# Two adaptive-norm layers: gated causal convolution, decayed retention, output projection, gated residual

A Trainium2 kernel in raw Bass, and a series of changes to it. Each change is traced through the code, then its result is given.

The kernel streams weight chunks through staging slots, splits each into a high and a low part on the Scalar and Vector engines, and multiplies them on the Tensor engine into two alternating PSUM tensors, `Z[0]` and `Z[1]`. Each `Z` holds two token tiles of 512 fp32 columns, so each tile fills one 2 KiB bank. In the output projection of a layer, four blocks of 512 columns are finished one after another: `square` on the Scalar engine sums the squares of a tile into `ssq`, and `gated` on the Vector engine multiplies the tile by the gate row into `og`. For layer 0, `cross` and `og_square` sum products of `og`, so that `x_variance` can form the next layer's norm before `x_new` has finished updating `xt`. Ordering between engines, and between most dependent instructions of one engine, is by counted semaphores.

## The inputs

The reference program's inputs, by name, type and shape:

~~~text
x: float32 [1, 256, 2048]
c: float32 [1, 2048]
positions: int32 [1, 256]
norm_pre: float32 [2, 2048]
norm_post: float32 [2, 2048]
w_ada: float32 [2, 2048, 6144]
b_ada: float32 [2, 6144]
w_in: float32 [2, 2048, 14336]
conv_w: float32 [2, 3, 2048]
gn_gain: float32 [2, 2048]
w_out: float32 [2, 4096, 2048]
~~~

## The kernel

This version passes the check below. Parts that the changes do not touch are left out, as marked.

~~~python
import math
from collections import namedtuple
from contextlib import ExitStack
from itertools import chain
import numpy as np
import concourse.bass as bass
from concourse import mybir
F32 = mybir.dt.float32
F32R = mybir.dt.float32r
I32 = mybir.dt.int32
ALU = mybir.AluOpType
ACT = mybir.ActivationFunctionType
P = 128
D = 2048
S = 256
LAYERS = 2
KT = D // P
NT = S // P
W_CONV = 2048
HEADS = 8
DK, DV = 128, 256
HALF = DK // 2
W_QK = HEADS * DK
CONV_K = 3
EPS = 1e-6
COL_GB, COL_GC, COL_U, COL_G = 0, W_CONV, 2 * W_CONV, 3 * W_CONV
COL_Q = 4 * W_CONV
COL_V = COL_Q + 2 * W_QK
COL_GR = COL_V + HEADS * DV
BLK = 512
TILES = BLK // P
CK = 4
GROUPS = KT // CK
TURNS = 4
NB = D // BLK
OUT_CH = 2 * D // (CK * P)
SLOTS = 4
RING = 4
COL = 32
QK, VV, GR, GC, UU, GG, GB = range(7)
BLOCKS = 7
BLOCK_COL = {VV: COL_V, GR: COL_GR, GC: COL_GC, UU: COL_U, GG: COL_G, GB: COL_GB}
OUT_ORDER = (0, 1, 2, 4, 5, 6, 7, 3)
PRM_B, PRM_PRE, PRM_GN, PRM_C, PRM_CW = 0, 96, 128, 160, 176
PRM = 272
FRONT_GROUPS = ((0, 2), (2, 2), (4, 4), (8, 4), (12, 4))
LAST_GROUP = len(FRONT_GROUPS) - 1
EARLY, EARLY_AFTER = (QK, VV, GR), 1
Chunk = namedtuple("Chunk", "out l j b g q first last k0 halves")
def chunk_table():
# ... lines 51 to 59 left out
    for l in range(LAYERS):
# ... lines 61 to 66 left out
        for nb in range(NB):
            for w in range(OUT_CH):
                table.append(Chunk(True, l, nb, 0, w, q, w == 0, w == OUT_CH - 1, CK * OUT_ORDER[w], 2))
            q += 1
    return table
CH = chunk_table()
AT_IN = {(c.l, c.j, c.b, c.g): n for n, c in enumerate(CH) if not c.out}
AT_OUT = {(c.l, c.j, c.g): n for n, c in enumerate(CH) if c.out}
FRONT = len(FRONT_GROUPS) * BLOCKS + len(EARLY)
HALVES = [sum(c.halves for c in CH[:n]) for n in range(len(CH) + 1)]
SPILL = 2
PART_NO, FIN_NO = {}, {}
for c in CH[:FRONT]:
    if c.g == 0:
        PART_NO[c.j, c.b] = len(PART_NO) + 1
    else:
        FIN_NO[c.g, c.b] = len(FIN_NO) + 1
NEXT = AT_IN[1, 0, 0, 0]
BY_TILES = [(AT_OUT[l, NB - 1, OUT_CH - 2], AT_OUT[l, NB - 1, OUT_CH - 1]) for l in range(LAYERS)] + [(NEXT, NEXT + 1)]
IN_RING = [(n, h) for n, c in enumerate(CH) if n != NEXT for h in range(c.halves)]
RING_NO = {nh: u for u, nh in enumerate(IN_RING)}
UNITS = [(0, g, half, None) for g in range(GROUPS) for half in range(2)]
UNITS += [(1, g, half, i) for i in range(NT) for g in range(2) for half in range(2)]
UNITS += [(1, g, half, None) for g in range(2, GROUPS) for half in range(2)]
UNIT = {u: k for k, u in enumerate(UNITS)}
COLUMNS = [(0, g, None) for g in range(len(FRONT_GROUPS))]
COLUMNS += [(1, g, i) for i in range(NT) for g in range(2)] + [(1, g, None) for g in (2, 3)]
COLUMN = {u: k for k, u in enumerate(COLUMNS)}
FRONT_CHUNKS = [(2 * g + part, kc) for g, (_, tiles) in enumerate(FRONT_GROUPS) for part in range(2)
                for kc in range(tiles)]
FRONT_FIRST = 2 * FRONT_GROUPS[0][1]
FRONT_BLOCKS = 2 * len(FRONT_GROUPS)
FRONT_VECTOR = {k: () for k in range(6)}
FRONT_VECTOR.update({6: (1, 3), 7: (1,), 8: (1, 3), 9: (1,)})
FRONT_LOAD = {2: 2, 4: 2, 7: 2, 9: 2, 11: 2, 14: 2, 15: 1, 16: 1, 17: 1, 18: 1, 19: 2, 20: 2,
              22: 1, 23: 1, 24: 1, 25: 1, 26: 2, 27: 2}
FRONT_USE = {1: ((2, 0), (2, 1)), 3: ((3, 0), (3, 1)), 7: ((4, 0), (4, 1)), 9: ((4, 2), (4, 3)),
# ... lines 104 to 108 left out
FRONT_ROW = {2: 2, 4: 3, 10: 4, 15: 5, 20: 6, 21: 7, 27: 8, 28: 9}
FRONT_SUM = FRONT_ROW
FRONT_MOD = {3: 2, 5: 3, 11: 4, 16: 5, 21: 6, 22: 7, 28: 8, 29: 9}
FRONT_H = {6: 1, 16: 2, 23: 3, 30: 4}
Steps_at = namedtuple("Steps_at", "rope radd trq qkt v scores p inner stats sgr yn mult tr yrhi yrlo"
                      " gcopy cu back tap sg gate ymul trg yhi ylo")
USUAL = Steps_at(rope=5, radd=6, trq=6, qkt=8, v=9, scores=7, p=9, inner=9, stats=11, sgr=13, yn=13, mult=14,
                 tr=14, yrhi=16, yrlo=17, gcopy=17, cu=21, back=22, tap=(22, 24, 25), sg=25, gate=29,
                 ymul=30, trg=30, yhi=32, ylo=33)
FIRST = Steps_at(rope=2, radd=3, trq=4, qkt=6, v=3, scores=6, p=8, inner=9, stats=11, sgr=7, yn=13, mult=13,
                 tr=17, yrhi=19, yrlo=20, gcopy=99, cu=8, back=9, tap=(11, 14, 15), sg=9, gate=10,
                 ymul=17, trg=21, yhi=23, ylo=24)
SECOND = USUAL._replace(gcopy=14, cu=18, back=19, tap=(19, 21, 22), sg=22, gate=26, ymul=27, trg=27, yhi=29, ylo=30)
ALL_TURNS = LAYERS * TURNS
MOST = 112
def base(t):
    return AT_IN[0, 0, 0, LAST_GROUP] if t == 0 else AT_IN[t // TURNS, t % TURNS, 0, 1 if t == 1 else 0]
def steps(t):
    return (FIRST, SECOND)[t] if t < 2 else USUAL
ADA = [(part, g) for g in range(GROUPS) for part in (1, 0)]
ADA_CHUNKS = [[base(t) + s for s in at] for t, at in (
    (1, (11, 12, 15, 16)), (1, (20, 22, 23, 24)), (2, (3, 4, 7, 8)), (2, (12, 15, 16, 17)),
    (2, (20, 21, 23, 26)), (3, (1, 3, 4, 7)), (3, (10, 12, 13, 15)), (3, (18, 20, 21, 23)))]
ADA_SUM = [base(t) + s for t, s in ((1, 18), (1, 24), (2, 10), (2, 18), (2, 27), (3, 8), (3, 16), (3, 24))]
GATE_CHUNKS, GATE_SUM, GATE_AT = (0, 2, 4, 5), 6, 7
def front_loaded(n):
    at = FRONT_FIRST + sum(count for m, count in FRONT_LOAD.items() if m < n)
    return FRONT_CHUNKS[at:at + FRONT_LOAD.get(n, 0)]
def on_vector(k, kc):
    return kc in FRONT_VECTOR[k]
def front_done(k, kc):
    upto = FRONT_CHUNKS[:FRONT_CHUNKS.index((k, kc)) + 1]
    return sum(on_vector(*c) == on_vector(k, kc) for c in upto)
def front_last(k):
    return max(kc for m, kc in FRONT_CHUNKS if m == k and not on_vector(k, kc))
def load_table():
    table = [("front", k, kc) for k, kc in FRONT_CHUNKS[:FRONT_FIRST]]
    for n, c in enumerate(CH):
        table.append(("w", n, 0))
        for m, at in enumerate(ADA_CHUNKS):
            if n in at:
                table.append(("ada", m, at.index(n)))
        if c.out and c.g in GATE_CHUNKS:
            table.append(("gate", NB * c.l + c.j, GATE_CHUNKS.index(c.g)))
        table += [("front", k, kc) for k, kc in front_loaded(n)]
    return table
LOADS = load_table()
RINGS = {True: [what for what in LOADS if what[0] == "front"], False: [what for what in LOADS if what[0] != "front"]}
PLACE = {what: i for ring in RINGS.values() for i, what in enumerate(ring)}
def stage_values():
    out = {}
    for ring in RINGS.values():
        at = [0] * SLOTS
        for i, (kind, n, kc) in enumerate(ring):
            at[i % SLOTS] += 32 if kind == "w" and not CH[n].out and CH[n].b == QK else 16
            out[kind, n, kc] = at[i % SLOTS]
    return out
STAGED = stage_values()
def build(nc, x, c, positions, norm_pre, norm_post, w_ada, b_ada, w_in, conv_w, gn_gain, w_out,
          consts, decay, out):
    ctx = ExitStack()
    with ctx:
        top = [-(-nc.sbuf_base // 64) * 64]
        def place(name, shape, dt=F32, at=None):
            offset = top[0] if at is None else at
            t = nc.alloc_sbuf_tensor_at(name, shape, dt, offset=offset)
            if at is None:
                size = 4
                for n in shape[1:]:
                    size *= n
                top[0] += -(-size // 32) * 32
            return t, offset
        def sb(name, shape, dt=F32):
            return place(name, shape, dt)[0]
        def sem(name):
            return ctx.enter_context(nc.semaphore(name))
# ... lines 185 to 210 left out
        nb4 = sb("nb4", [P, 4])
        ssq = sb("ssq", [P, NT, NB])
        xsq = sb("xsq", [P, NT])
        x_floor = sb("x_floor", [P, NT])
# ... lines 215 to 237 left out
        def wide(t):
            return t[:, :, :].rearrange("p a s -> p (a s)")
        def tok(t):
            return wide(t).rearrange("p (i n) -> p i n", i=NT)
        def psum(name):
            return ctx.enter_context(nc.psum_tensor(name, [P, NT, BLK], F32))
        Z = [psum("Z0"), psum("Z1")]
        A, B = psum("A"), psum("B")
        def four(t):
            return t[:, :, :].rearrange("p a (q s) -> p (a q) s", q=2)
# ... lines 248 to 255 left out
        s_lo = sem("w_lo_done")
        s_pe = sem("half_chunks_multiplied")
        s_z = [sem(f"z_free{i}") for i in range(2)]
        s_tp = sem("params_transposed")
        s_prm = sem("params_copied")
# ... lines 261 to 311 left out
        s_ylo = sem("yconv_split")
        s_o0 = sem("out_first_tile")
        s_sq = sem("o_squared")
        s_og = sem("o_gated")
        s_ogsq = sem("gated_o_squared")
        s_cross = sem("x_times_gated_o_summed")
        s_xn = sem("x_new")
        s_out = sem("out_stored")
# ... lines 320 to 323 left out
            def __init__(self, eng, s):
                self.eng, self.s, self.n = eng, s, 0
            def then(self, ins):
                ins.then_inc(self.s, 1)
                self.n += 1
            def wait(self):
                self.eng.wait_ge(self.s, self.n)
        def slot_of(n):
            return PLACE["w", n, 0] % SLOTS
        def turn_of(n):
            return [t for t in range(ALL_TURNS) if 0 <= n - base(t) < 40]
        def z_free(q):
            return s_z[q % 2], (q - FRONT) // 2 + 1
        def block_no(t, b):
            return CH[AT_IN[t // TURNS, t % TURNS, b, GROUPS - 1]].q
        def taken(t, b):
            if t == 0:
                return {QK: (s_zc, 1), GR: (s_sgr, 1), UU: (s_cu, 1), GG: (s_sg, 1), GB: (s_gate, 1)}[b]
            if t == 1 and b in EARLY:
                return {QK: (s_zc, 2), VV: (s_ev, 1), GR: (s_sgr, 2)}[b]
            return z_free(block_no(t, b))
        def fin(b):
            return FIN_NO[LAST_GROUP, b]
        def front_tile(k, kc):
            i = PLACE["front", k, kc] % SLOTS
            cols = P * FRONT_GROUPS[k // 2][1]
            tile = front_stage[:, i, :, :] if i < SLOTS - 1 else front_last_stage[:, :, :]
            tile = tile.rearrange("p a n -> p (a n)").rearrange("p (a n) -> p a n", n=cols)
            return tile, s_fstage[i], STAGED["front", k, kc]
        def front_rows_of(k, kc):
            rows = CK * CK // FRONT_GROUPS[k // 2][1]
            return rows * kc, rows
        def front_acc(k):
            return acc if k % 2 == 0 else acc2
        def xt_bank(l, g):
            return A if l and g % 2 else B
        def z_of(t, b):
            if t == 1 and b in EARLY:
                return early[EARLY.index(b)][:, :, :]
            return part[:, b, :, :] if t == 0 else Z[block_no(t, b) % 2][:, :, :]
        def z_done(t, b):
            if t == 1 and b in EARLY:
                return z_free(block_no(t, b))
            return s_pe, HALVES[AT_IN[t // TURNS, t % TURNS, b, GROUPS - 1] + 1]
        def gc_buf(t):
            return part[:, GC, :, :] if t == 0 else tok(R3)
        def cu_buf(t):
            return part[:, UU, :, :] if t == 0 else tok(R2)
        def sg_buf(t):
            return part[:, GG, :, :] if t == 0 else tok(R3)
        def gate_buf(t):
            return part[:, GB, :, :] if t == 0 else tok(R2)
        def sgr_buf(t):
            return part[:, GR, :, :] if t == 0 else tok(R2)
        def yn_buf(t):
            return part[:, QK, :, :] if t == 0 else tok(R1)
        def p_buf(t):
            at = part[:, VV, :, :].rearrange("p a s -> p (a s)") if t < 2 else wide(R4)
            return at[:, 0:2 * 3 * P].rearrange("p (h s) -> p h s", h=2)
        def behind_buf(t):
            return behind[t % TURNS] if t else behind_0
        def tap_row(t, k):
            row = taps[t % TURNS][:, k, :] if t % TURNS < TURNS - 1 else v_sb[:, k, :] if k < 2 else acc2[:, :]
            return row.rearrange("p (o f) -> p o f", o=1).broadcast_to([P, NT, BLK])
        def gate_bank(t):
            return four(B if t == 0 else A)
        def w_bufs(n, h):
            if n == NEXT:
                return next_hi[:, h, :, :], next_lo[:, h, :, :]
            u = RING_NO[n, h] % RING
            return w_hi[:, u, :, :], w_lo[:, u, :, :]
        def w_free(n, h):
            if n == NEXT:
                return HALVES[AT_OUT[0, NB - 1, OUT_ORDER.index(GROUPS + 1)] + 1]
            if RING_NO[n, h] < RING:
                return 0
            m, k = IN_RING[RING_NO[n, h] - RING]
            return HALVES[m] + k + 1
        def unit_tiles(half):
            return range(4) if half is None else range(2 * half, 2 * half + 2)
        def tokens(i):
            return slice(0, S) if i is None else slice(i * P, (i + 1) * P)
        def group_units(l, g):
            return max(k for k, u in enumerate(UNITS) if u[0:2] == (l, g)) + 1
        def og_no(l, nb, i):
            if l == 0:
                return NT * nb + i + 1
            return NT * NB + nb + 1
        def tmp_buf(g):
            return (R1, R3)[g % 2]
        @block.sync
        def _(sp):
            def rows_of(w, kc):
                return w[kc * CK * P:(kc + 1) * CK * P, :].rearrange("(a p) n -> p a n", p=P)
            for i in range(NT):
                sp.dma_start(xt[:, i, :], x[0, i * P:(i + 1) * P, :]).then_inc(s_x, 16)
            for what in LOADS:
# ... lines 421 to 423 left out
                if i >= SLOTS:
                    was, m, k = ring[i - SLOTS]
                    if was == "w":
                        sp.wait_ge(s_lo, HALVES[m + 1])
                    elif was == "front":
                        sp.wait_ge(s_fv if on_vector(m, k) else s_front, front_done(m, k))
                    else:
# ... lines 431 to 433 left out
                if kind == "front":
# ... lines 435 to 438 left out
                    sp.dma_start(front_tile(n, kc)[0], src).then_inc(s_fstage[slot], 16)
                elif kind == "ada":
                    part_, g = ADA[n]
                    col = part_ * D + g * BLK
                    sp.dma_start(dst, rows_of(w_ada[1, :, :], kc)[:, :, col:col + BLK]).then_inc(s_stage[slot], 16)
                elif kind == "gate":
                    col = 2 * D + (n % NB) * BLK
                    sp.dma_start(dst, rows_of(w_ada[n // NB, :, :], kc)[:, :, col:col + BLK])\
                        .then_inc(s_stage[slot], 16)
                else:
                    ch = CH[n]
                    if ch.out:
                        src = rows_of(w_out[ch.l, :, :], OUT_ORDER[ch.g])[:, :, ch.j * BLK:(ch.j + 1) * BLK]
# ... lines 452 to 476 left out
        def _(act):
            N = nc.scalar
            def cast(n, h):
                if h == 0:
                    act.wait_ge(s_stage[slot_of(n)], STAGED["w", n, 0])
                if w_free(n, h):
                    act.wait_ge(s_pe, w_free(n, h))
                N.copy(w_bufs(n, h)[0], stage[:, slot_of(n), 2 * h:2 * h + 2, :]).then_inc(s_hi, 1)
            def h_unit(l, g, half, i):
# ... lines 486 to 504 left out
            def h_full(l, k0, tiles):
                for k in range(k0, k0 + tiles, 2):
                    h_unit(l, k // 4, k % 4 // 2, None)
            def x_scaled(g):
                if g == 0:
                    act.wait_ge(s_pow, 1)
                else:
                    act.wait_ge(s_xt, COLUMN[0, g - 1, None] + 1)
                k0, tiles = FRONT_GROUPS[g]
                for i in range(NT):
                    ins = N.activation(v_sb[:, i, 0:P * tiles], xt[:, i, P * k0:P * (k0 + tiles)], ACT.Copy,
                                       scale=rs2[:, NT + i:NT + i + 1])
                ins.then_inc(s_xs, 1)
            def square(l, nb, i):
                if i == 0:
                    act.wait_ge(s_o0, NB * l + nb + 1)
                else:
                    act.wait_ge(s_pe, HALVES[AT_OUT[l, nb, OUT_CH - 1] + 1])
                if l + nb:
                    act.wait_ge(s_sq, 2 * (NB * l + nb - 1) + i + 1)
                zz = Z[CH[AT_OUT[l, nb, 0]].q % 2]
                N.activation(tok(R3)[:, i, :], zz[:, i, :], ACT.Square,
                             accum_out=ssq[:, i, nb:nb + 1]).then_inc(s_sq, 1)
            def squares(l, nb):
                for i in range(NT):
                    square(l, nb, i)
            def og_square(nb, i):
                act.wait_ge(s_og, og_no(0, nb, i))
                if nb + i:
                    act.wait_ge(s_ogsq, NT * nb + i)
                N.activation(wide(R4)[:, 0:BLK], og[:, i, nb * BLK:(nb + 1) * BLK], ACT.Square,
                             accum_out=ogsq[:, i, nb:nb + 1]).then_inc(s_ogsq, 1)
# ... lines 537 to 560 left out
            h_full(0, *FRONT_GROUPS[0])
            for n, ch in enumerate(CH):
                if n:
                    cast(n, 0)
                if 0 <= n - SPILL < FRONT and CH[n - SPILL].g == 0:
                    was = CH[n - SPILL]
                    act.wait_ge(s_pe, HALVES[n - SPILL + 1])
                    N.copy(early[EARLY.index(was.b)][:, :, :] if was.j else part[:, was.b, :, :], Z[was.q % 2][:, :, :])\
                        .then_inc(s_part, 1)
# ... lines 570 to 582 left out
                if ch.out and ch.j == 0 and ch.g == 2:
                    act.wait_ge(s_pe, HALVES[AT_OUT[ch.l, 0, 0]])
                    gate_bias = b_ada[ch.l, 2 * D:3 * D]
                    act.dma_start(rows[:, 0, :], gate_bias.partition_broadcast(P)).then_inc(s_rows, 16)
# ... lines 587 to 678 left out
        def _(dve):
            V = nc.vector
            me = Chain(dve, s_vd)
            def low(n, h):
                hi, lo = w_bufs(n, h)
                dve.wait_ge(s_hi, HALVES[n] + h + 1)
                V.tensor_tensor(lo, stage[:, slot_of(n), 2 * h:2 * h + 2, :], hi.bitcast(F32), ALU.subtract)\
                    .then_inc(s_lo, 1)
            def ada_chunk(what, kc, count):
                i = PLACE[what]
                dve.wait_ge(s_stage[i % SLOTS], STAGED[what])
                if kc == 0:
                    m, g = count // GROUPS, 0
                    dve.wait_ge(s_sum, FRONT_BLOCKS + min(m, len(ADA)))
                    if m > len(ADA):
                        dve.wait_ge(s_gsum, m - len(ADA))
                else:
                    dve.wait_ge(s_adac, count)
                for a in range(CK):
                    k = CK * kc + a
                    w = stage[:, i % SLOTS, a, :]
                    if k == 0:
                        ins = V.tensor_scalar(acc[:, :], w, c_silu[:, k:k + 1], None, ALU.mult)
                    else:
                        ins = V.scalar_tensor_tensor(acc[:, :], w, c_silu[:, k:k + 1], acc[:, :],
                                                     ALU.mult, ALU.add)
                    if a < CK - 1:
                        me.then(ins)
                        me.wait()
                    else:
                        ins.then_inc(s_adac, 1)
            def mods(k, l, part_, k0, tiles, bank):
                dve.wait_ge(s_sum, k + 1)
                cols = slice(part_ * KT + k0, part_ * KT + k0 + tiles)
                me.then(V.tensor_reduce(c_sum[:, 0:tiles], bank[:, 0:P * tiles].rearrange("p (t r) -> p t r", r=P),
                                        mybir.AxisListType.X, ALU.add))
                me.wait()
                V.tensor_tensor(mod[:, l, cols], c_sum[:, 0:tiles],
                                prm[:, PRM_B + 48 * l + cols.start:PRM_B + 48 * l + cols.stop], ALU.add)\
                    .then_inc(s_mod, 1)
            def gains(l, k0, tiles, count):
                dve.wait_ge(s_mod, count)
                V.scalar_tensor_tensor(ga[:, l, k0:k0 + tiles], mod[:, l, KT + k0:KT + k0 + tiles], 1.0,
                                       prm[:, PRM_PRE + KT * l + k0:PRM_PRE + KT * l + k0 + tiles],
                                       ALU.add, ALU.mult).then_inc(s_ga, 1)
            def h_split(l, g, half, i=None):
                k, lo = unit_tiles(half), tokens(i)
                tmp = tmp_buf(g)[:, k.start:k.stop, lo]
                k, hi = slice(4 * g + k.start, 4 * g + k.stop), slice(S + lo.start, S + lo.stop)
                unit = UNIT[l, g, half, i]
                if l:
                    dve.wait_ge(s_tmp, unit + 1)
                    V.tensor_copy(H[:, k, lo], tmp).then_inc(s_hhi, 1)
                dve.wait_ge(s_hhi, unit + 1)
                V.tensor_tensor(H[:, k, hi], tmp, H[:, k, lo].bitcast(F32), ALU.subtract).then_inc(s_h, 1)
            def variance(src, col):
                var = var2[:, col:col + 1]
                me.then(V.tensor_reduce(var, src, mybir.AxisListType.X, ALU.add))
                me.wait()
                V.tensor_scalar(var, var, 1.0 / D, EPS, ALU.mult, ALU.add).then_inc(s_var, 1)
            def diagonal(i):
                V.tensor_scalar(diag[:, i, :], ident[:, 0:P], rs2[:, NT + i:NT + i + 1], None, ALU.mult)\
                    .then_inc(s_diag, 1)
            def gated(l, nb, i):
                zz = Z[CH[AT_OUT[l, nb, 0]].q % 2]
                if i == 0:
                    dve.wait_ge(s_gp, NB * l + nb + 1)
                dve.wait_ge(s_sq, 2 * (NB * l + nb) + i + 1)
                V.tensor_tensor(og[:, i, nb * BLK:(nb + 1) * BLK], zz[:, i, :], wide(R2)[:, 0:BLK], ALU.mult)\
                    .then_inc(s_og if l == 0 or i == 0 else z_free(CH[AT_OUT[l, nb, 0]].q)[0], 1)
            def cross(nb, i):
                cols = slice(nb * BLK, (nb + 1) * BLK)
                dve.wait_ge(s_og, og_no(0, nb, i))
                if i:
                    dve.wait_ge(s_cross, nb + 1)
                elif nb:
                    dve.wait_ge(*z_free(CH[AT_OUT[0, nb - 1, 0]].q))
                V.tensor_tensor_reduce(wide(R4)[:, BLK:2 * BLK], og[:, i, cols], xt[:, i, cols], 2.0, 0.0,
                                       ALU.mult, ALU.add, xog[:, i, nb:nb + 1])\
                    .then_inc(*((s_cross, 1) if i == 0 else (z_free(CH[AT_OUT[0, nb, 0]].q)[0], 1)))
            def x_variance(i):
                sums = [terms[:, i, k:k + 1] for k in range(2)]
                if i == 0:
                    dve.wait_ge(s_cross, NB)
                else:
                    dve.wait_ge(*z_free(CH[AT_OUT[0, NB - 1, 0]].q))
                me.then(V.tensor_reduce(sums[0], xog[:, i, :], mybir.AxisListType.X, ALU.add))
                dve.wait_ge(s_ogsq, NT * (NB - 1) + i + 1)
                me.then(V.tensor_reduce(sums[1], ogsq[:, i, :], mybir.AxisListType.X, ALU.add))
                dve.wait_ge(s_pow, 2 + 2 * i)
                me.wait()
                me.then(V.tensor_scalar(sums[1], sums[1], rs2[:, i:i + 1], sums[0], ALU.mult, ALU.add))
                me.wait()
                me.then(V.tensor_scalar(sums[1], sums[1], rs2[:, i:i + 1], x_floor[:, i:i + 1], ALU.mult, ALU.add))
                me.wait()
                V.tensor_scalar(var2[:, NT + i:NT + i + 1], sums[1], D * EPS, 1.0 / D, ALU.max, ALU.mult).then_inc(s_var, 1)
            def gate_row(l, nb):
                dve.wait_ge(s_rows, 32 * (l + 1))
                dve.wait_ge(s_gsum, NB * l + nb + 1)
                cols = slice(nb * BLK, (nb + 1) * BLK)
                me.then(V.tensor_tensor(wide(R2)[:, 0:BLK], B[:, 0, :], rows[:, 0, cols], ALU.add))
                me.wait()
                V.tensor_tensor(wide(R2)[:, 0:BLK], wide(R2)[:, 0:BLK], rows[:, 1, cols], ALU.mult)\
                    .then_inc(s_gp, 1)
            def o_end(l, i):
                dve.wait_ge(s_sq, 2 * (NB * l + NB - 1) + i + 1)
                variance(ssq[:, i, :], i)
                gated(l, NB - 1, i)
            def x_new(l, i, piece):
                if piece == 0:
                    dve.wait_ge(s_pow, 2 + 2 * i if l == 0 else 6 + i)
                    if i == 0 or l == 0:
                        dve.wait_ge(s_og, og_no(l, NB - 1, i))
                    else:
                        dve.wait_ge(*z_free(CH[AT_OUT[l, NB - 1, 0]].q))
                cols = slice(piece * D // 2, (piece + 1) * D // 2)
                V.scalar_tensor_tensor(xt[:, i, cols], og[:, i, cols], rs2[:, i:i + 1], xt[:, i, cols],
                                       ALU.mult, ALU.add).then_inc(s_xn, 1)
            def conv_tap(t, n_back):
                row, b = tap_row(t, CONV_K - 1 - n_back), behind_buf(t)
                if n_back == 0:
                    dve.wait_ge(s_taps, 16 * CONV_K * (t + 1))
                    dve.wait_ge(s_in, t + 1)
                    if t:
                        dve.wait_ge(s_trg, t)
                    dve.wait_ge(*taken(t, UU))
                    me.then(V.tensor_tensor(tok(R4), cu_buf(t), row, ALU.mult))
                    return
                at_ = b[:, n_back - 1, :, :]
                dve.wait_ge(s_back[n_back - 1], 48 * (t + 1))
                me.then(V.tensor_tensor(at_, at_, row, ALU.mult))
                me.wait()
                ins = V.tensor_tensor(tok(R4), tok(R4), at_, ALU.add)
                if n_back == CONV_K - 1:
                    ins.then_inc(s_cv, 1)
                else:
                    me.then(ins)
            def front_rows(k, kc):
                tile, sem_, value = front_tile(k, kc)
                at, rows_ = front_rows_of(k, kc)
                sums = front_acc(k)[:, 0:P * FRONT_GROUPS[k // 2][1]]
                dve.wait_ge(sem_, value)
# ... lines 821 to 825 left out
                    if (kc, a) == (first, 0):
                        ins = V.tensor_scalar(sums, tile[:, a, :], c_a, None, ALU.mult)
                    else:
                        me.wait()
                        ins = V.scalar_tensor_tensor(sums, tile[:, a, :], c_a, sums, ALU.mult, ALU.add)
                    me.then(ins)
                me.wait()
                dve.sem_inc(s_fv, 1)
            def front_row(k):
                cols = slice(0, P * FRONT_GROUPS[k // 2][1])
                dve.wait_ge(s_front, front_done(k, front_last(k)))
                if not FRONT_VECTOR[k]:
                    if k > 1:
                        dve.wait_ge(s_sum, k - 1)
                    V.tensor_copy(front_acc(k)[:, cols], A[:, k % 2, cols]).then_inc(s_row, 1)
                else:
                    V.tensor_tensor(front_acc(k)[:, cols], A[:, k % 2, cols], front_acc(k)[:, cols], ALU.add)\
                        .then_inc(s_row, 1)
            def front_mods(k):
                mods(k, 0, 1 - k % 2, *FRONT_GROUPS[k // 2], A[:, k % 2, :])
                if k % 2:
                    gains(0, *FRONT_GROUPS[k // 2], k + 1)
            def front_split(g):
                k0, tiles = FRONT_GROUPS[g]
                for k in range(k0, k0 + tiles, 2):
                    h_split(0, k // 4, k % 4 // 2)
            V.memset(ones[:, :], 1.0).then_inc(s_ones, 1)
            V.memset(c_cols[:, :, :], 0.0).then_inc(s_ones, 1)
            for i, (col, n) in enumerate(((PRM_PRE, 80), (PRM_B, 96), (PRM_CW, 96))):
                dve.wait_ge(s_tp, i + 1)
                V.tensor_copy(prm[:, col:col + n], (Z[0], Z[0], Z[1])[i][:, i % 2, 0:n]).then_inc(s_prm, 1)
            dve.wait_ge(s_prm, 3)
            dve.wait_ge(s_xsq, 2)
            V.tensor_scalar(var2[:, NT:2 * NT], xsq[:, :], 1.0 / D, EPS, ALU.mult, ALU.add).then_inc(s_var, 1)
            me.then(V.tensor_scalar(x_floor[:, :], xsq[:, :], D * EPS, None, ALU.add))
            front_row(0)
            front_mods(0)
            front_row(1)
            front_mods(1)
            low(0, 0)
            h_split(0, 0, 0)
            ada_seen = 0
            for n, ch in enumerate(CH):
                if n == NEXT + 1:
                    dve.wait_ge(s_pow, 3)
                    diagonal(0)
                if n:
                    low(n, 0)
                if 0 <= n - SPILL < FRONT and CH[n - SPILL].g > 0:
                    was = CH[n - SPILL]
                    dve.wait_ge(s_pe, HALVES[n - SPILL + 1])
                    if was.g == 1:
                        dve.wait_ge(s_part, PART_NO[0, was.b])
                    else:
                        dve.wait_ge(s_fin, FIN_NO[was.g - 1, was.b])
                    dst = v_sb[:, :, :] if (was.g, was.b) == (LAST_GROUP, VV) else part[:, was.b, :, :]
                    V.tensor_tensor(dst, Z[was.q % 2][:, :, :], part[:, was.b, :, :], ALU.add).then_inc(s_fin, 1)
                for b in EARLY:
                    last = AT_IN[0, 1, b, GROUPS - 1]
                    if n == last + SPILL:
                        dve.wait_ge(s_pe, HALVES[last + 1])
                        dve.wait_ge(s_part, PART_NO[1, b])
                        V.tensor_tensor(z_of(1, b), Z[block_no(1, b) % 2][:, :, :], z_of(1, b), ALU.add)\
                            .then_inc(z_free(block_no(1, b))[0], 1)
                if n == NEXT + 1:
                    o_end(0, 1)
                    cross(NB - 1, 1)
                    h_split(1, 0, 0, 0)
                    x_variance(1)
                    x_new(0, 1, 0)
                    h_split(1, 0, 1, 0)
                    dve.wait_ge(s_pow, 5)
                    diagonal(1)
                if ch.halves > 1:
                    low(n, 1)
                if n == NEXT:
                    o_end(0, 0)
                    cross(NB - 1, 0)
                    x_variance(0)
                    x_new(0, 0, 0)
                if n == NEXT + 1:
                    for half in range(2):
                        h_split(1, 1, half, 0)
                    x_new(0, 0, 1)
                    x_new(0, 1, 1)
                    for g in range(2):
                        for half in range(2):
                            h_split(1, g, half, 1)
                if n in FRONT_MOD:
                    front_mods(FRONT_MOD[n])
                if n in FRONT_ROW:
                    front_row(FRONT_ROW[n])
                if n in FRONT_H:
                    front_split(FRONT_H[n])
                for k, kc in FRONT_USE.get(n, ()):
                    if on_vector(k, kc):
                        front_rows(k, kc)
                if ch.l == 1 and not ch.out and ch.j == 0 and ch.b == QK and ch.g > 1:
                    for half in range(2):
                        h_split(1, ch.g, half)
                for m, at_n in enumerate(ADA_SUM):
                    if n in ADA_CHUNKS[m]:
                        kc = ADA_CHUNKS[m].index(n)
                        ada_chunk(("ada", m, kc), kc, ada_seen)
                        ada_seen += 1
                    if n == at_n + 2:
                        part_, g = ADA[m]
                        mods(FRONT_BLOCKS + m, 1, part_, CK * g, CK, A[:, 0, :])
                        if m % 2:
                            gains(1, CK * g, CK, FRONT_BLOCKS + m + 1)
                if ch.out and ch.g in GATE_CHUNKS:
                    kc = GATE_CHUNKS.index(ch.g)
                    ada_chunk(("gate", NB * ch.l + ch.j, kc), kc, ada_seen)
                    ada_seen += 1
                if ch.out and ch.g == 1 and ch.j > 0:
                    for i in range(NT):
                        gated(ch.l, ch.j - 1, i)
                        if ch.l == 0:
                            cross(ch.j - 1, i)
                if ch.out and ch.g == GATE_AT:
                    gate_row(ch.l, ch.j)
                for t in turn_of(n):
                    at, s = steps(t), n - base(t)
                    if s == at.rope:
                        every = [tab[:, :, :].rearrange("p i (o f) -> p i o f", o=1).broadcast_to([P, NT, 8, HALF])
                                 for tab in (cos_t, sin_t)]
                        z = z_of(t, QK).rearrange("p i (o f) -> p i o f", f=HALF)
                        r1, r2 = (tok(r).rearrange("p i (o f) -> p i o f", f=HALF) for r in (R1, R2))
                        if t == 0:
                            dve.wait_ge(s_tab, 1)
                            dve.wait_ge(s_fin, fin(QK))
                            dve.wait_ge(s_h, group_units(0, GROUPS - 1))
                        else:
                            dve.wait_ge(*z_done(t, QK))
                            dve.wait_ge(s_trg if t > 1 else s_trq, t)
                        V.tensor_tensor(r1, z, every[0], ALU.mult)
                        V.tensor_tensor(r2, z, every[1], ALU.mult).then_inc(taken(t, QK)[0], 1)
                    if s == at.radd:
                        r1, r2 = (wide(r).rearrange("p (o e f) -> p o e f", e=2, f=HALF) for r in (R1, R2))
                        dve.wait_ge(*taken(t, QK))
                        V.tensor_tensor(r1[:, :, 0, :], r1[:, :, 0, :], r2[:, :, 1, :], ALU.subtract)
                        V.tensor_tensor(r1[:, :, 1, :], r1[:, :, 1, :], r2[:, :, 0, :], ALU.add).then_inc(s_rope, 1)
# ... lines 968 to 1025 left out
            for i in range(NT):
                o_end(1, i)
                for piece in range(2):
                    x_new(1, i, piece)
        @block.gpsimd
        def _(pool):
            G = nc.gpsimd
            me = Chain(pool, s_pd)
            def step(ins):
                me.then(ins)
                me.wait()
            def rstd(k, cols):
                pool.wait_ge(s_var, k)
                G.tensor_tensor(rs2[:, cols], var2[:, cols], mhalf[:, cols], ALU.pow).then_inc(s_pow, 1)
# ... lines 1040 to 1069 left out
            def zeros(t):
                for n_back in (1, 2):
                    ins = G.memset(behind_buf(t)[0:n_back, n_back - 1, 0, :], 0.0)
                    if n_back == 1:
                        me.then(ins)
                me.wait()
                ins.then_inc(s_zero, 1)
# ... lines 1077 to 1097 left out
        def _(pe):
            T = nc.tensor
            I = ident[:, 0:P]
            def z_wait(n):
                ch = CH[n]
                if not ch.first or ch.q < 2:
                    return
                was = CH[ch.q - 2]
                if ch.q - 2 < FRONT and was.g == 0:
                    pe.wait_ge(s_part, PART_NO[was.j, was.b])
                elif ch.q - 2 < FRONT:
                    pe.wait_ge(s_fin, FIN_NO[was.g, was.b])
                else:
                    pe.wait_ge(*z_free(ch.q - 2))
            def products(n, h, i):
                ch = CH[n]
                z = Z[ch.q % 2]
                for a in (2 * h, 2 * h + 1):
# ... lines 1116 to 1127 left out
                if i == 0 and ch.out and ch.last and h == 1:
                    ins.then_inc(s_o0, 1)
                if i == NT - 1:
                    ins.then_inc(s_pe, 1)
            def by_tiles(pair):
                z_wait(pair[0])
                for i in range(NT):
                    for n in pair:
# ... lines 1136 to 1143 left out
                        for h in range(2):
                            if n >= NEXT and not CH[n].out:
                                pe.wait_ge(s_h, UNIT[1, n - NEXT, h, i] + 1)
                            if i == 0:
                                pe.wait_ge(s_lo, HALVES[n] + h + 1)
                            products(n, h, i)
            def front_chunk(k, kc):
# ... lines 1151 to 1161 left out
            def bridge(dst, times):
                for _ in range(times):
                    T.matmul(dst[:, 0:2 * P], I, prm[:, 0:2 * P], start=True, stop=True)
            def over_partitions(bank, src=acc, tiles=TILES):
                for t in range(tiles):
                    ins = T.transpose(bank[:, t * P:(t + 1) * P], src[:, t * P:(t + 1) * P], I)
                ins.then_inc(s_sum, 1)
            def front_sum(k):
                pe.wait_ge(s_row, k + 1)
                over_partitions(A[:, k % 2, :], front_acc(k), FRONT_GROUPS[k // 2][1])
            def front_columns(g):
                pe.wait_ge(s_xs, g + 1)
                k0, tiles = FRONT_GROUPS[g]
                for i in range(NT):
                    for k in range(k0, k0 + tiles):
                        t = k % 4
                        ins = T.transpose(xt_bank(0, g)[:, i, t * P:(t + 1) * P], v_sb[:, i, (k - k0) * P:(k - k0 + 1) * P], I)
                ins.then_inc(s_xt, 1)
            def x_columns(l, g, tile=None):
                for i in range(NT) if tile is None else (tile,):
                    for k in range(CK * g, CK * g + CK):
                        t = k % 4
                        ins = T.matmul(xt_bank(l, g)[:, i, t * P:(t + 1) * P], xt[:, i, k * P:(k + 1) * P],
                                       diag[:, i, :], start=True, stop=True)
                ins.then_inc(s_xt, 1)
            def turned(dst, src):
                for e in range(4):
                    for i in range(NT):
                        ins = T.transpose(dst[:, e, i * P:(i + 1) * P], src[:, i, e * P:(e + 1) * P], I)
                return ins
# ... lines 1192 to 1202 left out
            bridge(Z[0][:, 0, :], 8)
            for n, ch in enumerate(CH):
                if n == NEXT:
                    z_wait(n)
# ... lines 1207 to 1212 left out
                if n not in chain(*BY_TILES):
                    z_wait(n)
                    for h in range(ch.halves):
# ... lines 1216 to 1218 left out
                        if ch.out and ch.j == 0 and h == 0:
                            g = OUT_ORDER[ch.g]
                            pe.wait_ge(s_ylo if g < GROUPS else s_yrlo, TURNS * ch.l + g % GROUPS + 1)
                        pe.wait_ge(s_lo, HALVES[n] + h + 1)
                        for i in range(NT):
                            products(n, h, i)
# ... lines 1225 to 1236 left out
                for m, at_n in enumerate(ADA_SUM):
                    if n == at_n:
# ... lines 1239 to 1241 left out
                        if s < USUAL.scores:
                            pe.wait_ge(s_ylo, t)
                        elif s < USUAL.tr:
                            pe.wait_ge(s_p, t + 1)
                        else:
# ... lines 1247 to 1303 left out
def constants():
    f = (np.float32(10000.0) ** (-np.arange(HALF, dtype=np.float32) / np.float32(HALF))).astype(np.float32)
    cst = np.zeros((P, P + HALF), np.float32)
    cst[:, :P] = np.eye(P, dtype=np.float32)
    cst[:, P:] = f[None, :]
    gamma = 1.0 - 2.0 ** (-5.0 - np.arange(HEADS))
    diff = np.arange(S)[None, :] - np.arange(P)[:, None]
    dec = np.where(diff[None] >= 0, gamma[:, None, None] ** np.maximum(diff, 0)[None], 0.0) * DK ** -0.5
    dec = dec.reshape(TURNS, 2, P, S).transpose(0, 2, 1, 3)
    return cst, np.ascontiguousarray(dec.astype(np.float32))
_INS = ["x", "c", "positions", "norm_pre", "norm_post", "w_ada", "b_ada", "w_in", "conv_w", "gn_gain", "w_out"]
def kernel(**inputs):
# ... lines 1316 to 1319 left out
    for name in _INS:
        a = np.ascontiguousarray(inputs[name])
        arrays[f"in_{name}"] = a
        args.append(nc.dram_tensor(f"in_{name}", a.shape, mybir.dt.from_np(a.dtype), kind="ExternalInput").ap())
    for name, a in zip(("consts", "decay"), constants()):
        arrays[name] = a
        args.append(nc.dram_tensor(name, a.shape, F32, kind="ExternalInput").ap())
    args.append(nc.dram_tensor("out", (1, S, D), F32, kind="ExternalOutput").ap())
# ... lines 1328 to 1331 left out
~~~

## The check

Each version is built for the chip and then run in the instruction-level simulator with its race detector on. The run must end, and the outputs must be finite and agree with the reference within bounds. A version can fail by a data race (a PSUM bank conflict among them), a semaphore race, a deadlock, NaN or inf, wrong values, a read of memory that it has not written, or a refusal by the build. The simulator fills memory that was never written with NaN and refuses most reads of bytes that still belong to an earlier tile.

## Change 1, to the kernel above

~~~diff
--- before.py
+++ after.py
@@ -749,10 +749,6 @@
             def cross(nb, i):
                 cols = slice(nb * BLK, (nb + 1) * BLK)
                 dve.wait_ge(s_og, og_no(0, nb, i))
-                if i:
-                    dve.wait_ge(s_cross, nb + 1)
-                elif nb:
-                    dve.wait_ge(*z_free(CH[AT_OUT[0, nb - 1, 0]].q))
                 V.tensor_tensor_reduce(wide(R4)[:, BLK:2 * BLK], og[:, i, cols], xt[:, i, cols], 2.0, 0.0,
                                        ALU.mult, ALU.add, xog[:, i, nb:nb + 1])\
                     .then_inc(*((s_cross, 1) if i == 0 else (z_free(CH[AT_OUT[0, nb, 0]].q)[0], 1)))
~~~

The change removes from `cross` the waits on `s_cross` and on the previous block's `z_free`, and leaves only the wait on `s_og`. Two things are to be checked: whether each `cross` writes `wide(R4)[:, BLK:2 * BLK]` only after the previous `cross` has finished writing it, and whether the counts that `x_variance` awaits still mean that all columns of `xog[:, i, :]` are written.

`gated` and `cross` both run on the Vector engine, in pairs: the branch at `ch.g == 1` issues `gated`, then `cross`, for each tile of blocks 0 to 2, and `o_end(0, i)` followed by `cross(NB - 1, i)` does so for block 3. `cross(nb, i)` waits for `s_og` at `og_no(0, nb, i)`, which is 2·nb + i + 1, so 1 to 8. Increment k is attached to the k-th `gated`, which stands behind `cross` number k − 1 in the strictly FIFO Vector queue. The Trainium skill ("VectorE: DVE Perf Modes") counts one intervening Vector instruction as enough to expose an earlier write, and here that instruction is itself awaited. The previous write of the `R4` half has therefore ended.

The `then_inc` of `cross` is untouched. `cross(0, 0)` to `cross(3, 0)` raise `s_cross` to 4, the `NB` that `x_variance(0)` awaits. `cross(3, 1)` raises the `z_free` count of block 3; `z_wait` keeps the next block of that parity from starting before it. Columns 0 to 2 of either tile come from earlier crosses in the same queue, so `xog[:, i, :]` is complete.

Verdict: it passes the check.

Result: the version passed the check.

## Change 2, to the kernel above

~~~diff
--- before.py
+++ after.py
@@ -888,7 +888,9 @@
                         V.tensor_tensor(z_of(1, b), Z[block_no(1, b) % 2][:, :, :], z_of(1, b), ALU.add)\
                             .then_inc(z_free(block_no(1, b))[0], 1)
                 if n == NEXT + 1:
-                    o_end(0, 1)
+                    gated(0, NB - 1, 1)
+                    dve.wait_ge(s_sq, 2 * NB)
+                    variance(ssq[:, 1, :], 1)
                     cross(NB - 1, 1)
                     h_split(1, 0, 0, 0)
                     x_variance(1)
@@ -899,7 +901,9 @@
                 if ch.halves > 1:
                     low(n, 1)
                 if n == NEXT:
-                    o_end(0, 0)
+                    gated(0, NB - 1, 0)
+                    dve.wait_ge(s_sq, 2 * NB - 1)
+                    variance(ssq[:, 0, :], 0)
                     cross(NB - 1, 0)
                     x_variance(0)
                     x_new(0, 0, 0)
~~~

In layer 0 the change replaces both `o_end` calls by their parts, with `gated` ahead of the `s_sq` wait and `variance`. Two things are to be checked: whether every column of `ssq[:, i, :]` is written before `variance` reduces it, and whether `s_var` still rises in the order that `rstd` counts, with no wait in `gated` depending on a later `s_var` increment.

`square(0, nb, i)` writes `ssq[:, i, nb:nb + 1]` and raises `s_sq` by one, and `squares` takes tile 0 before tile 1. The square of block nb and tile i is number 2·nb + i + 1, so tile 0 owns numbers 1, 3, 5, 7 and tile 1 owns 2, 4, 6, 8. The waits now placed before `variance` are `2 * NB - 1` = 7 and `2 * NB` = 8. `gated(0, NB - 1, i)` has already awaited 2·3 + i + 1, the same two numbers. All four columns are written when `variance` reduces them.

`s_var` gets 1 from the `tensor_scalar` on `xsq`, 2 from `variance(ssq[:, 0, :], 0)`, 3 from `x_variance(0)`, 4 from `variance(ssq[:, 1, :], 1)` and 5 from `x_variance(1)`. `gated` raises no `s_var`, so moving it shifts no number. `gated` awaits `s_gp`, raised by `gate_row` earlier in the Vector queue, and `s_sq`, raised by `square` after `s_o0`, `s_pe` and older `s_sq` counts. None of these needs a variance, so no circle closes.

Verdict: it passes the check.

Result: the version passed the check.

## Change 3, on top of change 2

~~~diff
--- before.py
+++ after.py
@@ -743,7 +743,10 @@
                 zz = Z[CH[AT_OUT[l, nb, 0]].q % 2]
                 if i == 0:
                     dve.wait_ge(s_gp, NB * l + nb + 1)
-                dve.wait_ge(s_sq, 2 * (NB * l + nb) + i + 1)
+                if l == 0 and nb == NB - 1:
+                    dve.wait_ge(*((s_o0, NB) if i == 0 else (s_pe, HALVES[AT_OUT[0, nb, OUT_CH - 1] + 1])))
+                else:
+                    dve.wait_ge(s_sq, 2 * (NB * l + nb) + i + 1)
                 V.tensor_tensor(og[:, i, nb * BLK:(nb + 1) * BLK], zz[:, i, :], wide(R2)[:, 0:BLK], ALU.mult)\
                     .then_inc(s_og if l == 0 or i == 0 else z_free(CH[AT_OUT[l, nb, 0]].q)[0], 1)
             def cross(nb, i):
~~~

For layer 0's last output block, `gated` now waits on `s_o0` or `s_pe`, the matmul counts, instead of on `s_sq`. Two things are to be checked: whether the awaited counts mean that all `products` into tile `i` of `zz` have finished, and whether `gated` on the Vector engine and `square` on the Scalar engine never access the same PSUM bank of `Z` at once.

`products` attaches `s_o0` to the last matmul of `h == 1` for `i == 0` of a block's last chunk, so `s_o0` at `NB` = 4 follows every product into tile 0 of block 3. `s_pe` rises once per half at `i == NT - 1`, and `HALVES[AT_OUT[0, nb, OUT_CH - 1] + 1]` counts through that last chunk, which covers tile 1. The Trainium skill ("PSUM — Partial Sum Buffer") has matmuls complete in program order, so the sums that `gated` reads are whole.

The other reader of `zz[:, i, :]` is `square(0, 3, i)`. For tile 0 it awaits `s_o0` at 4 and `s_sq` at 2·2 + 1 = 5, an older square. `gated(0, NB - 1, 0)` awaits `s_gp` at 4 and the same `s_o0` at 4; the `s_sq` wait for 7 stands behind it, before `variance`. Once the matmul finishes, Scalar and Vector may both read this tile, 512 fp32 or exactly one bank, on all partitions. The same page makes two reads of one bank and quadrant a collision on the chip. Tile 1 shares its `s_pe` count likewise, but is issued later, at `NEXT + 1`.

Verdict: it fails with a data race.

Result: the version failed with a data race.

~~~text
PsumBankConflict: PSUM bank conflict (core 0): Activation READ(Z0) and the earlier DVE READ(Z0) both use PSUM bank 0, partitions 0-31, and nothing orders them: the earlier instruction is DVE instruction #754 and engine Activation is only synchronized with DVE instructions through #749. Two engines may not access one 2048-byte PSUM bank within the same 32-partition quadrant at the same time, reads included and whether or not their bytes overlap (here partitions 0-127 on DVE and 0-127 on Activation): the bank is one single-ported RAM per partition and the hardware does not arbitrate. On trn2 the NEFF runs to completion and NRT reports TRAINIUM_NC_ERROR_TYPE_PSUM_COLLISION (NRT_EXEC_COMPLETED_WITH_ERR, code 1004), a colliding read can return corrupted data and a colliding Activation or DVE write is mostly dropped; measured for every pairing of a PE write, an Activation read or write and a DVE read or write in one block, clean across quadrants and across banks. Order the two with a semaphore wait, or put them on different banks. (neuron-cc's scheduler fences such pairs, in a pass concourse does not run; Tile serializes the accesses to each PSUM bank.)
[cut]
~~~

## Change 4, to the kernel above

~~~diff
--- before.py
+++ after.py
@@ -743,7 +743,10 @@
                 zz = Z[CH[AT_OUT[l, nb, 0]].q % 2]
                 if i == 0:
                     dve.wait_ge(s_gp, NB * l + nb + 1)
-                dve.wait_ge(s_sq, 2 * (NB * l + nb) + i + 1)
+                if l == 0 and nb == NB - 1:
+                    dve.wait_ge(*((s_o0, NB) if i == 0 else (s_pe, HALVES[AT_OUT[0, nb, OUT_CH - 1] + 1])))
+                else:
+                    dve.wait_ge(s_sq, 2 * (NB * l + nb) + i + 1)
                 V.tensor_tensor(og[:, i, nb * BLK:(nb + 1) * BLK], zz[:, i, :], wide(R2)[:, 0:BLK], ALU.mult)\
                     .then_inc(s_og if l == 0 or i == 0 else z_free(CH[AT_OUT[l, nb, 0]].q)[0], 1)
             def cross(nb, i):
~~~

For layer 0's last output block, `gated` now waits on `s_o0` or `s_pe` instead of on `s_sq`; `o_end` is unchanged. Two things are to be checked: whether every such `gated` call is ordered after the `square` that reads the same PSUM bank of `Z`, and whether the new counts mean that all `products` into tile `i` of `zz` have finished.

The branch at `ch.g == 1` calls `gated(ch.l, ch.j - 1, i)`, and `ch.j` ends at 3, so it reaches blocks 0 to 2 only. Block 3 of layer 0 is gated inside `o_end(0, i)`, whose first line awaits `s_sq` at 2·3 + i + 1, that is 7 or 8, and then issues `variance` and `gated` on the same in-order queue. Increment 7 + i belongs to `square(0, 3, i)` itself, so that read of tile i has completed before `gated` can be issued. With 512 fp32 per tile, tile 1 lies in another bank.

For tile 0, `s_o0` is raised by the last matmul of half 1 of each block's last chunk, once per block, so 4 marks block 3. For tile 1, `s_pe` rises per half at `i == NT - 1`, and `HALVES[AT_OUT[0, nb, OUT_CH - 1] + 1]` includes the last chunk. The Trainium skill ("TensorE: Matmul & The Clock Gate") has matmuls complete in program order, so the earlier products into each tile are done too. `square` awaited these same counts.

Verdict: it passes the check.

Result: the version passed the check.
